# Gated linear-attention layer then sliding-window attention layer for prompt and sample tokens

A Trainium2 kernel in Tile, and a series of changes to it. Each change is traced through the code, then its result is given.

Most matrix products run on TensorE in fp16 high and low halves over the three `PASSES`, accumulate in PSUM and are evacuated by ScalarE and VectorE. The first layer works head by head and spills its results to DRAM; `a_out` projects them and adds the residual. The second layer runs in windows numbered n: each holds the projection steps of one (group, chunk), or in the last three windows products of `Pair`, as `fill`, attention steps of earlier chunks as `A` and `B`, and sample-token steps popped from `boundary`. Its output projection forms seven products per pair of chunks in `Pair`, four of them with operands that `sums` builds. Tile hands out slots per tag, and while `pin[0]` is set `order` chains each TensorE instruction behind the previous one.

## The inputs

The reference program's inputs, by name, type and shape:

~~~text
x_prompt: float32 [1, 2048, 1024]
x_sample: float32 [8, 4, 1024]
state_gla: float32 [1, 8, 4, 128, 512]
cache_swa_k: float32 [8, 128, 4, 64]
cache_swa_v: float32 [8, 128, 4, 64]
a_norm: float32 [1, 1024]
a_w_in: float32 [1, 1024, 5136]
a_w_gate2: float32 [1, 16, 512]
a_b_gate: float32 [1, 512]
a_out_norm: float32 [1, 512]
a_w_out: float32 [1, 2048, 1024]
kv_norm: float32 [1024]
w_k: float32 [1024, 256]
w_v: float32 [1024, 256]
k_norm: float32 [64]
b_norm: float32 [1, 1024]
b_w_in: float32 [1, 1024, 4096]
b_q_norm: float32 [1, 64]
b_sinks: float32 [1, 32]
b_w_out: float32 [1, 2048, 1024]
~~~

## The kernel

This version passes the check below. Parts that the changes do not touch are left out, as marked.

~~~python
from contextlib import ExitStack
import numpy as np
import concourse.bass as bass
import concourse.tile as tile
from concourse import mybir
from concourse.masks import make_identity
F32 = mybir.dt.float32
F16 = mybir.dt.float16
BF16 = mybir.dt.bfloat16
U8 = mybir.dt.uint8
AF = mybir.ActivationFunctionType
ALU = mybir.AluOpType
AX = mybir.AxisListType
PSUM = bass.MemoryType.PSUM
DRAM = bass.MemoryType.DRAM
P = 128
D = 1024
SEQ = 2048
NCH = SEQ // P
NBL = 4
KT = D // P
AH, DK, DV = 4, 128, 512
RANK = 16
HD = 64
NKV = 4
GRP = 8
NS, TS = 8, 4
SMP = NS * TS
WIN = 128
PAST = 4096
EPS = 1e-6
BW = 2048
LEVELS = (64, 32, 16, 8, 4, 2, 1)
SU = 1024.0
SW = 1024.0
DESC = 1.0 / (SU * SW)
SQ = 64.0
SST = 1.0
SOG = 16.0
OSC = 1.0 / (SOG * SW)
SWB = 256.0
OSCB = 1.0 / (4.0 * SWB)
OA = SQ * SST
VB = 8.0
PB = 1024.0
NW = 12
NG = 2
SMC = 3
NV = 5
KL = 5
QL = 9
PR = (1, 4, 2, 0)
class Ctx:
    pass
def build(tc, i, o):
    nc = tc.nc
    ctx = ExitStack()
    with ctx:
        cp = ctx.enter_context(tc.tile_pool(name="cp", bufs=1))
        sb = ctx.enter_context(tc.tile_pool(name="sb", bufs=2))
        ps = ctx.enter_context(tc.tile_pool(name="ps", bufs=1, space=PSUM))
        dr = ctx.enter_context(tc.tile_pool(name="dr", bufs=1, space=DRAM))
        _body(tc, nc, cp, sb, ps, dr, i, o)
def _body(tc, nc, cp, sb, ps, dr, i, o):
    uniq = [0]
    def nm(s):
        uniq[0] += 1
        return f"{s}_{uniq[0]}"
    def T(tag, shape, dt, bufs=None):
        return sb.tile(shape, dt, tag=tag, name=nm(tag), **({} if bufs is None else {"bufs": bufs}))
    def PT(tag, shape, dt=F32, bufs=1):
        return ps.tile(shape, dt, tag=tag, name=nm(tag), bufs=bufs)
    def C(tag, shape, dt):
        return cp.tile(shape, dt, tag=tag, name=tag)
    pin = [False, None]
    def order(x):
        if pin[0] and pin[1] is not None:
            tc.add_manual_dep(x.ins, pin[1].name, mybir.DependencyInfo(mybir.DependencyClass.NoSync, mybir.DependencyReason.DATA), reason="order")
        pin[1] = x.ins
        return x
    def mm(*a, **k):
        return order(nc.tensor.matmul(*a, **k))
    def tp(*a):
        return order(nc.tensor.transpose(*a))
    def later(dst, src, q=nc.sync):
        tc.keep_in_program_order(q.dma_start(dst, src))
# ... lines 87 to 104 left out
    dve.memset(one_b, 1.0)
    def gain(t, src, load):
        load(t, src.rearrange("(k p) -> p k", p=P))
        dve.tensor_scalar(t, t, SW, None, ALU.mult)
# ... lines 109 to 112 left out
    hsd = dr.tile([SMP, D], F32, tag="hsd", name="hsd")
    rtd = dr.tile([P, NCH, 4, HD], F32, tag="rtd", name="rtd")
    ogd = [dr.tile([P, 2, BW], F16, tag=f"ogd{c}", name=f"ogd{c}") for c in range(NCH)]
    ogd2 = [dr.tile([P, 2, 2, D], F16, tag=f"oge{c}", name=f"oge{c}") for c in range(NCH)]
    wfd = [dr.tile([P, 8, 2, 512], F16, tag=f"wf{n}", name=f"wf{n}") for n in range(7)]
    ud = [dr.tile([P, 2, D], F16, tag=f"ud{c}", name=f"ud{c}") for c in range(NCH - 4, NCH)]
    hd = [dr.tile([P, D], F32, tag=f"hd{c}", name=f"hd{c}") for c in range(NCH)]
    def weave(main, fill):
        main, fill = list(main), list(fill)
        done = 0
        for n, f in enumerate(main):
            f()
            upto = len(fill) * (n + 1) // len(main)
            for g in fill[done:upto]:
                g()
            done = upto
        for g in fill[done:]:
            g()
    def run(steps):
        for f in steps:
            f()
# ... lines 134 to 137 left out
    def behind(steps, n):
        def one(f):
            with tc.high_priority(offset=-n):
                f()
# ... lines 142 to 148 left out
    def split(dst, src, sc=None, eng=dve):
        hi, lo = dst
        if sc is None:
            act(hi, src, AF.Copy)
            eng.tensor_tensor(lo, src, hi, ALU.subtract)
        else:
            act(hi, src, AF.Copy, scale=sc)
            dve.scalar_tensor_tensor(lo, src, sc, hi, ALU.mult, ALU.subtract)
    class Unit:
        def __init__(self, parts, ncol, gs, kts, groups=0):
            self.ncol, self.t, self.pre, self.groups = ncol, None, None, groups
            self.parts, self.gs, self.kts = parts, gs, list(kts)
        def steps(self):
            if self.pre is not None:
                return [self.fetch]
            return [lambda half=half: self.load(half) for half in range(2)]
        def convert(self, half, dst):
# ... lines 166 to 181 left out
            for n in range(nk):
                d = slice(n * ncol, (n + 1) * ncol)
                k = self.kts[half * nk + n]
                split((dst(0)[:, d], dst(1)[:, d]), raw[:, d], gs[:, k : k + 1])
        def load(self, half):
            if self.t is None:
                self.t = T("W", [P, 2, 1024], F16, NW)
            self.convert(half, lambda hl: self.t[:, hl, half * 512 : half * 512 + 512])
        def prepare(self):
            uniq[0] += 1
            self.pre = dr.tile([P, 2, 1024], F16, tag=f"pre{uniq[0]}", name=f"pre{uniq[0]}")
            def one(half):
                t = T("pst", [P, 2, 512], F16, 2)
                self.convert(half, lambda hl: t[:, hl])
                nc.gpsimd.dma_start(self.pre[:, :, half * 512 : half * 512 + 512], t)
            return behind([lambda half=half: one(half) for half in range(2)], 200)
        def fetch(self):
            self.t = T("W", [P, 2, 1024], F16, NW)
            nc.sync.dma_start(self.t, self.pre)
        def __call__(self, k, hl, s):
            return self.t.rearrange("p z (k c) -> p z k c", c=self.ncol)[:, hl, k, s]
    ALL = slice(0, None)
# ... lines 204 to 210 left out
        def steps(self):
            return [f for u in self.units for f in u.steps()]
        def prepare(self):
            return [f for u in self.units for f in u.prepare()]
        def __call__(self, kt, hl, s=ALL):
            return self.units[kt // self.per](kt % self.per, hl, s)
        def cols(self, n):
            return [lambda kt, hl, x=x: self(kt, hl, slice(x * P, (x + 1) * P)) for x in range(n)]
    PASSES = ((0, 0), (0, 1), (1, 0))
    def proj_steps(out, lhs, rhs, nk, per=4):
        todo = [(k, n, a, b) for k in range(nk) for n, (a, b) in enumerate(PASSES)]
        box = []
        def step(part):
            if not box:
                box.append(out())
            for k, n, a, b in part:
                mm(box[0], lhs(k, a), rhs(k, b), start=k == 0 and n == 0, stop=k == nk - 1 and n == 2)
        return [lambda part=todo[x : x + per]: step(part) for x in range(0, len(todo), per)], box
    def norm_T(xh, n, dst, both=False, flat=False):
        junk = T("og", [P, 512], BF16, 1)
        ss = T("ss", [P, 3], F32, 4)
        act(junk[:n], xh[0], AF.Square, accum_out=ss[:n, 0:1])
        if both:
            junk = T("S", [P, 512], F32, 1)
            dve.tensor_tensor_reduce(junk, xh[1], xh[1], 1.0, 0.0, ALU.mult, ALU.add, ss[:, 1:2])
        else:
            act(junk[:n], xh[1], AF.Square, accum_out=ss[:n, 1:2])
        dve.tensor_tensor(ss[:n, 2:3], ss[:n, 0:1], ss[:n, 1:2], ALU.add)
        r = rsqrt(ss[:n, 2:3], n, 1.0 / D / SU / SU, EPS / SU / SU)
        xt = [T("ogT", [P, D], F16, 2) for _ in range(2)]
        for half in range(2):
            cs = slice(half * 512, half * 512 + 512)
            if both is None:
                pool.tensor_scalar(xh[half], xh[half], r[:n, 0:1], None, ALU.mult)
                split((xt[0][:n, cs], xt[1][:n, cs]), xh[half], eng=pool)
            else:
                split((xt[0][:n, cs], xt[1][:n, cs]), xh[half], r[:n, 0:1])
        for hl in range(2):
            if flat:
                nc.sync.dma_start(dst(hl), xt[hl][:n])
            else:
                nc.sync.dma_start(dst(hl), xt[hl][:n], transpose=True)
# ... lines 253 to 304 left out
    def glow_u(j):
        glow(uT[j], 512, gl[:, j])
# ... lines 307 to 326 left out
    class Blk:
        def __init__(self, h, j, w):
            self.h, self.j, self.w = h, j, w
            self.v, self.sg = {}, {}
# ... lines 331 to 334 left out
                def fin(at=at, box=box):
                    t = T(at + "T", [P, 512], F32, 1)
                    act(t, box[0], AF.Copy, scale=DESC * SQ)
                    setattr(self, at, t)
                out += st + [fin]
            def lg():
                self.bt = T("bt", [P, 512], F32, 2)
                logs(gl[:, self.j], self.h, 512, rmask, self.bt)
# ... lines 343 to 353 left out
            def fin():
                for at, t in zip("qk", pt):
                    x = T(at + "T", [P, 512], F32, 1)
                    act(x, t, AF.Copy, scale=DESC * SQ)
                    setattr(self, at, x)
                self.bt = T("bt", [P, 512], F32, 2)
                logs(gl[:, 0], self.h, 512, rmask, self.bt)
# ... lines 361 to 366 left out
                def fin(which=which, box=box):
                    if which == 0:
                        v = T("v", [P, 2, 512], F16, 4)
                        split((v[:, 0], v[:, 1]), box[0], DESC * SQ)
                        self.v[c] = v
                    else:
                        s = T("sg", [P, 512], F32, 4)
                        act(s, box[0], AF.Tanh, scale=0.5 * DESC)
                        dve.scalar_tensor_tensor(s, s, 1.0, box[0], ALU.add, ALU.mult)
                        self.sg[c] = s
                out += st + [fin]
            return out
        def level_steps(self):
            def diag():
                S = self.S = T("S", [P, 512], F32, 1)
                Sv = S.rearrange("p (c t) -> p c t", t=P)
                E = T("E", [P, 512], F32, 2)
                dve.tensor_tensor(E, self.q, self.k, ALU.mult)
                X = T("X", [P, 2, 512], F16, 2)
# ... lines 386 to 391 left out
            def level(li, m):
                bt, S, qT, kT = self.bt, self.S, self.q, self.k
                NB = 256 // m
                btv = bt.rearrange("p (B z m) -> p B z m", z=2, m=m)
                ref = btv[:, :, 0, m - 1 : m].to_broadcast([P, NB, m])
                E = T("E", [P, 512], F32, 2)
# ... lines 398 to 410 left out
                X = T("X", [P, 2, 512], F16, 2)
# ... lines 412 to 428 left out
        def decay_steps(self):
            def qe_():
# ... lines 431 to 434 left out
                dve.tensor_tensor(E0, E0, self.q, ALU.mult)
                qe = self.qe = T("qe", [P, 2, 512], F16, NG)
                split((qe[:, 0], qe[:, 1]), E0)
            def ke_():
                E1 = T("E", [P, 512], F32, 2)
# ... lines 440 to 444 left out
                split((kx[:, 0], kx[:, 1]), E1)
                ke = self.ke = T("ke", [P, 2, 512], F16, NG)
                nc.sync.dma_start(ke.rearrange("p a (c d) -> p (a c) d", d=P), kx.rearrange("p a x -> p (a x)"), transpose=True)
            def sh_():
                Sh = self.Sh = T("Sh", [P, 2, 512], F16, NG)
                split((Sh[:, 0], Sh[:, 1]), self.S, SST / (SQ * SQ))
            return behind([qe_, ke_, sh_], 300)
        def chunk_steps(self, c):
            s = slice(c * P, (c + 1) * P)
            h, j = self.h, self.j
            first = j == 0 and c == 0
            last = j == NBL - 1 and c == 3
            box = {}
            def kv():
                v = self.v[c]
                pkv = PT("kv", [P, 512])
                for n, (a, b) in enumerate(PASSES):
                    mm(pkv, self.ke[:, a, s], v[:, b], start=n == 0, stop=n == 2)
                sn = T("st", [P, 512], F32, 2)
                box["old"] = state[0]
                if first:
# ... lines 466 to 469 left out
            def out():
                v = self.v[c]
                po = box["po"] = PT("o", [P, 512], bufs=2)
                for n, (a, b) in enumerate(PASSES):
                    mm(po, self.Sh[:, a, s], v[:, b], start=n == 0, stop=first and n == 2)
                if not first:
                    sh = box["old"][1]
                    for n, (a, b) in enumerate(PASSES):
                        mm(po, self.qe[:, a, s], sh[:, b], start=False, stop=n == 2)
            def upd():
                sn = box["sn"]
# ... lines 481 to 488 left out
            def norm():
# ... lines 490 to 494 left out
                r = rsqrt(ss[:, 0:1], P, k2 / DV, k2 * EPS * OA * OA * DK)
                dve.scalar_tensor_tensor(og, po, r[:, 0:1], self.sg[c], ALU.mult, ALU.mult)
            return behind([kv, out, upd, norm], -20) + [lambda: spill_og(box["og"], ogd[j * 4 + c], h, pool)]
    state = [None]
    def spill_og(og, dst, h, eng):
        ot = T("ogT", [P, 2, 512], F16, 2)
        split((ot[:, 0], ot[:, 1]), og, eng=eng)
        nc.sync.dma_start(dst[:, :, h * 512 : (h + 1) * 512], ot)
    def spill_halves(og, c, g):
        ot = T("ogT", [P, 2, 512], F16, 2)
        split((ot[:, 0], ot[:, 1]), og, eng=pool)
        nc.sync.dma_start(ogd2[c].rearrange("p a k x -> p (a k) x")[:, :, g * 256 : (g + 1) * 256], ot.rearrange("p a (k x) -> p (a k) x", k=2))
    def sproj_steps(tiles, nk, act_hi_lo, kts=None, bank=("pj", 2)):
        box = []
        kts = kts or list(range(nk))
        def one(x, w):
            if x % 8 == 0:
                n = min(8, len(tiles) - x)
                box.append(PT(bank[0], [P, 512], bufs=bank[1])[:, : n * 2 * SMP].rearrange("p (x z t) -> p x z t", z=2, t=SMP))
            out = box[x // 8][:, x % 8]
            a_ = act_hi_lo()
            for k in range(nk):
                wide = lambda: mm(out, w(k, 0), a_[:, kts[k]], start=k == 0, stop=k == nk - 1)
                if k == 0:
                    wide()
                mm(out[:, 0, :], w(k, 1), a_[:, kts[k], 0, :], start=False, stop=False)
                if k > 0:
                    wide()
        def total(dst, x0, x1, scale):
            for a in range(x0, x1, 1):
                if a == x0 or a % 8 == 0:
                    b = min(x1, a // 8 * 8 + 8)
                    src = box[a // 8][:, a % 8 : b - a // 8 * 8]
                    d = dst[:, a - x0 : b - x0]
                    act(d, src[:, :, 1], AF.Copy, scale=scale)
                    dve.scalar_tensor_tensor(d, src[:, :, 0], scale, d, ALU.mult, ALU.add)
        return [lambda x=x, w=w: one(x, w) for x, w in enumerate(tiles)], total
    def silu2(g):
        t = T("sq2", [P, 4, SMP], F32, 1)
        act(t, g, AF.Tanh, scale=0.5 * DESC)
        dve.scalar_tensor_tensor(g, t, 1.0, g, ALU.add, ALU.mult)
    ogTs = [None]
    class SampleA:
        def __init__(self, h, w):
            self.h, self.w = h, w
        def proj_steps(self):
            w = self.w
            st, total = sproj_steps([w.q, w.k] + w.v.cols(4) + w.g.cols(4), KT, lambda: uTs)
            def fin():
                self.qkv = T("sqk", [P, 6, SMP], F32, 1)
                total(self.qkv, 0, 6, DESC * SQ)
                self.sg = T("ssg", [P, 4, SMP], F32, 1)
                total(self.sg, 6, 10, 1.0)
                silu2(self.sg)
            if self.h == 0:
                st.append(lambda: glow(uTs, SMP, gls))
            return st + [fin]
        def steps(self):
            h = self.h
# ... lines 554 to 557 left out
            def dup3(t, src):
                split((t[:, 0], t[:, 1]), src.unsqueeze(1).to_broadcast([P, 3, SMP]))
                return t
            def diag():
                if h == 0:
                    ogTs[0] = T("ogTs", [P, 16, 2, SMP], F16, 1)
                bx["bt"] = T("sbt", [P, SMP], F32, 1)
                logs(gls, h, SMP, rms, bx["bt"])
                qs, ks = self.qkv[:, 0, :], self.qkv[:, 1, :]
                S = bx["S"] = T("S", [96, SMP], F32, 1)
                X0 = dup3(T("ssm", [P, 2, 3, SMP], F16, 1), ks)
                X1 = dup3(T("sq2", [P, 2, 3, SMP], F16, 1), qs)
                pd = PT("lev", [P, 512])
                for n, (a, b) in enumerate(PASSES):
                    mm(pd[:96, :SMP], f(X0, a), X1[:, b, 0, :], start=n == 0, stop=n == 2)
                dve.tensor_tensor(S, pd[:96, :SMP], id3, ALU.mult)
            def level(li, m):
# ... lines 575 to 579 left out
                E = T("k1", [P, SMP], F32, 2)
# ... lines 581 to 586 left out
                X = dup3(T("ssm", [P, 2, 3, SMP], F16, 1), E)
                pl = PT("lev", [P, 512])
                pv = pl[:96, :16].rearrange("p (B m) -> p B m", m=m)
                for n, (a, b) in enumerate(PASSES):
                    mm(pv, f(X, a), vw(X[:, b, 0, :])[:, :, 1, :], start=n == 0, stop=n == 2)
                dve.copy_predicated(vw(S)[:, :, 1, :], lvs[:, li, :].rearrange("p (B m) -> p B m", m=m), pv)
            def mid():
                bt, S = bx["bt"], bx["S"]
                qs, ks = self.qkv[:, 0, :], self.qkv[:, 1, :]
                Sh = bx["Sh"] = T("Sh", [96, SMP], F16, NG)
                act(Sh, S, AF.Copy, scale=SST / (SQ * SQ))
                dve.scalar_tensor_tensor(Sh[32:64], S[32:64], SST / (SQ * SQ), Sh[32:64], ALU.mult, ALU.subtract)
                E0 = T("k1", [P, SMP], F32, 2)
                act(E0, bt, AF.Exp, scale=1.0 / 16)
# ... lines 601 to 656 left out
            def fin():
                po = bx["po"]
                ob = T("pst", [SMP, 512], F32, 2)
                ss = T("ss", [P, 3], F32, 4)
                act(ob, po, AF.Square, accum_out=ss[:SMP, 0:1])
                k2 = (2.0 / (DESC * SOG)) ** 2
                r = rsqrt(ss[:SMP, 0:1], SMP, k2 / DV, k2 * EPS * OA * OA * DK)
                dve.tensor_scalar(ob, po, r[:SMP, 0:1], None, ALU.mult)
                pt = PT("tr", [P, 4, SMP], bufs=2)
                for x in range(4):
                    tp(pt[:, x, :], ob[:, x * P : (x + 1) * P], idf[:SMP, :SMP])
                sg = self.sg
                dve.tensor_tensor(sg, pt, sg, ALU.mult)
                split((ogTs[0][:, h * 4 : h * 4 + 4, 0, :], ogTs[0][:, h * 4 : h * 4 + 4, 1, :]), sg)
            return [diag, lambda: level(0, 2), lambda: level(1, 1), mid, stack] + [lambda b=b: seq(b) for b in range(NS)] + [fin]
    def out_w(w, half, gs):
        return Cols(w, half * 512, 512, gs, 4)
# ... lines 674 to 685 left out
        def steps(self):
            return [f for w in self.kv + [self.q, self.g] for f in w.steps()]
        def prepare(self):
            return [f for w in self.kv + [self.q, self.g] for f in w.prepare()]
    gw = [GroupW(g) for g in range(NKV)]
    tags = ["pst"]
    UP = [4 * (m // 2) + m % 2 for m in range(8)]
    def form_steps(m):
        b, f = {}, {}
        def load():
            for n, (r, z) in enumerate(((0, 0), (0, 1), (1, 0), (1, 1))):
                t = T(("wraw", "wraw", "qT", "kT")[n], [P, 512], F32, 3 if n < 2 else 1)
                k = UP[m] + 2 * r
                nc.sync.dma_start(t, i["b_w_out"][0][k * P : (k + 1) * P, z * 512 : z * 512 + 512])
                b[r, z] = t
            f[0], f[3], f[5] = b[0, 0], b[1, 0], b[1, 1]
        def put(n):
            def sub(x, y):
                t = T("sth", [P, 512], F32, 2)
                pool.tensor_tensor(t, x, y, ALU.subtract)
                f[n] = t
            if n == 2:
                sub(b[0, 1], b[0, 0])
            elif n == 1:
                sub(b[1, 1], f[2])
            elif n == 4:
                sub(b[1, 1], b[0, 1])
            elif n == 6:
                sub(b[1, 0], f[1])
            t = T(tags[0], [P, 2, 512], F16, 2)
            tags.append(tags.pop(0))
            split((t[:, 0], t[:, 1]), f[n], SWB)
            nc.gpsimd.dma_start(wfd[n][:, m], t)
# ... lines 719 to 770 left out
    for n, (h, j) in enumerate(blocks):
# ... lines 772 to 803 left out
        else:
            for c in range(3):
# ... lines 806 to 811 left out
                weave(cur.vg_steps(c + 1, (0, 1) if n else (1,)), mix(cur.chunk_steps(c) + lv[(0,3,6)[c]:(3,6,8)[c]], sparts[(0,3,7)[c]:(3,7,99)[c]]) + more)
                if j == NBL - 2 and h + 1 < AH and c == 0:
                    hw[h + 1] = head_weights(h + 1)
                    for u in hw[h + 1].qk:
# ... lines 816 to 818 left out
        if n == 0:
# ... lines 820 to 866 left out
            dve.tensor_scalar(sinkr, psk, 8.0, None, ALU.mult)
        prev_tail = cur.chunk_steps(3) + (nxt.decay_steps() if nxt else [])
        if j == NBL - 1:
            sparts = samp.steps()
            prev_tail += sparts[:4]
            del sparts[:4]
            if nxt is None:
                prev_tail += sparts
        cur = nxt
    def a_out(c):
        ot, hs = [], []
        def load():
            for q in range(4):
                ot.append(box_o["first"][:, q] if c == 0 else T(("sg", "v")[c % 2], [P, 8, P], F16, 4))
                nc.sync.dma_start(ot[q], ogd[c][:, q % 2, q // 2 * D : q // 2 * D + D], transpose=True)
        def fin(half, pp):
            cs = slice(half * 512, half * 512 + 512)
            xr = T("X", [P, 512], F32, 2)
            nc.sync.dma_start(xr, i["x_prompt"][0, c * P : (c + 1) * P, cs])
            h = T(("E", "st")[half], [P, 512], F32, 2)
            dve.scalar_tensor_tensor(h, pp, OSC, xr, ALU.mult, ALU.add)
            nc.sync.dma_start(hd[c][:, cs], h)
            hs.append(h)
            if half == 0:
                return
            cc = c % 4
            if c >= NCH - 4:
                norm_T(hs, P, lambda hl: ud[cc][:, hl], flat=True)
                return
            if cc == 0:
                uT[c // 4] = T("uT", [P, KT, 2, 512], F16, 4)
            u = uT[c // 4]
            norm_T(hs, P, lambda hl: u[:, :, hl, cc * P : (cc + 1) * P])
        out = []
        for half, w in enumerate((wo, wo1)):
            st, box = proj_steps(lambda half=half: PT(("pj", "o")[half], [P, 512], bufs=2), lambda k, a: ot[k // 8 * 2 + a][:, k % 8, :], w, 16)
            out.append(st + [lambda half=half, box=box: fin(half, box[0])])
        return load, out
    def out_sample(tiles, half, finish_s, kts=None, sc=OSC):
        st, total = sproj_steps(tiles, len(kts or range(16)), lambda: ogTs[0], kts, (("lev", "kv")[half], 1))
        def fin():
            t = T("ssg", [P, 4, SMP], F32, 1)
            total(t, 0, 4, sc)
            pt = PT("tr", [SMP, 512], bufs=2)
            for x in range(4):
                tp(pt[:, x * P : (x + 1) * P], t[:, x, :], idf)
            finish_s(half, pt)
        return st + [fin]
    def a_finish_s(half, pt):
        cs = slice(half * 512, half * 512 + 512)
        xr = T("X", [SMP, 512], F32, 2)
        nc.sync.dma_start(xr, xs_in[:, cs])
        h = T("st", [SMP, 512], F32, 2)
        dve.tensor_tensor(h, pt, xr, ALU.add)
        nc.sync.dma_start(hsd[:, cs], h)
        if half == 1:
            h0 = T("E", [SMP, 512], F32, 2)
            nc.sync.dma_start(h0, hsd[:, :512])
            norm_T((h0, h), SMP, lambda hl: uTs[:, :, hl, :])
    aout = [a_out(c) for c in range(NCH)]
    tail = NCH - 2
    lead = 4
    few = 2
    each = (len(prep) - 3 * few) // (tail - lead + 1) + 1
    aout[0][0]()
    todo = []
    for c in range(lead):
        todo += [aout[c + 1][0]] + mix(aout[c][1][0] + aout[c][1][1], some(few if c else 0))
    weave(prev_tail, todo)
    tags += ["qe", "ke", "Sh"]
    for c in range(lead, tail):
        aout[c + 1][0]()
        weave(aout[c][1][0] + aout[c][1][1], some(each))
        if c == 7:
            for half, w in enumerate((wo, wo1)):
                run(out_sample(w.cols(4), half, a_finish_s))
    def rope_mul(eng, t1, t2, src, ct, st):
        H2 = HD // 2
        sh = list(src.shape)
        hs = [sh[0], sh[1], H2]
        eng.tensor_tensor(t1, src, ct.unsqueeze(1).to_broadcast(sh), ALU.mult)
        eng.tensor_tensor(t2[:, :, :H2], src[:, :, H2:], st[:, :H2].unsqueeze(1).to_broadcast(hs), ALU.mult)
        eng.tensor_tensor(t2[:, :, H2:], src[:, :, :H2], st[:, H2:].unsqueeze(1).to_broadcast(hs), ALU.mult)
    h3 = lambda t: t.rearrange("p (h d) -> p h d", d=HD)
    Vall = T("rmask", [P, NV, 2, HD], F16, 1)
    Vt = [Vall[:, n] for n in range(NV)]
    Kd = [dr.tile([P, NKV, 2, P], F16, tag=f"Kd{c}", name=f"Kd{c}") for c in range(NCH)]
    Vd = [dr.tile([P, NKV, 2, HD], F16, tag=f"Vd{c}", name=f"Vd{c}") for c in range(NCH)]
    skvd = dr.tile([P, NKV, SMP], F32, tag="skvd", name="skvd")
    KK = T("lvm", [P, NKV, 2, P], F16, 1)
    Kring = T("gl", [P, 2, 5, P], F16, 1)
    pool.memset(KK[:, :, 1, HD:], 0.0)
    class BBlk:
        def __init__(self, g, c, w, prev):
            self.g, self.c, self.w = g, c, w
            self.prev = prev if c > 0 else None
        def steps(self):
# ... lines 964 to 966 left out
            lhs = lambda k, a: u[:, k, a, ts]
            qst, qb = proj_steps(lambda: PT("pj", [P, 512], bufs=2), lhs, w.q, KT, 2)
            if g == 0:
                kst, kb = proj_steps(lambda: PT("tr", [P, 512], bufs=2), lhs, kvw, KT, 2)
            else:
                kst, kb = [], []
            gst, gb = proj_steps(lambda: PT("tr" if g else "pj", [P, 512], bufs=2), lhs, w.g, KT, 2)
            def q_norm():
                ss = T("ss9", [P, 8], F32, 2)
# ... lines 976 to 989 left out
            def k_norm():
# ... lines 991 to 997 left out
                V = T("w2", [P, NKV, 2, HD], F16, 1)
# ... lines 999 to 1015 left out
            def k_fetch():
                V = Vt[(g * NCH + c) % NV]
# ... lines 1018 to 1026 left out
            def q_split():
# ... lines 1028 to 1030 left out
                Q = self.Q = T("X", [P, GRP, P], F16, 2)
# ... lines 1032 to 1098 left out
            def first():
                weights()
                values(0)
# ... lines 1102 to 1107 left out
    class SampleB:
        def __init__(self, g, w):
            self.g, self.w = g, w
        def proj_steps(self):
            w = self.w
            first = [x for v in w.kv for x in v.cols(NKV)]
            st, total = sproj_steps(w.q.cols(4) + w.g.cols(4) + first, KT, lambda: uTs)
            def fin():
                if first:
                    t = T("sq1", [P, NKV, SMP], F32, 1)
                    total(t, 8, 12, 1.0)
                    nc.sync.dma_start(skvd, t)
                self.qk = T("sqk", [P, 5, SMP], F32, 1)
                nc.sync.dma_start(self.qk[:, 0, :], skvd[:, self.g])
                total(self.qk[:, 1:], 0, 4, 1.0)
                self.sg = T("ssg", [P, 4, SMP], F32, 1)
                total(self.sg, 4, 8, 1.0)
                silu2(self.sg)
            return st + [fin]
        def steps(self):
# ... lines 1128 to 1155 left out
            def norm_k():
# ... lines 1157 to 1167 left out
                KK = bx["KK"] = T("sKK", [N, 2, HD], F16, 1)
# ... lines 1169 to 1176 left out
            def split_q():
# ... lines 1178 to 1181 left out
                QL = bx["QLs"] = T("Sh", [N, GRP, HD], F16, NG)
# ... lines 1183 to 1194 left out
            def norm_3():
                QL = bx["QLs"]
# ... lines 1197 to 1202 left out
            def cache():
# ... lines 1204 to 1207 left out
                KC = bx["KC"] = T("ke", [P, NS, 2, HD], F16, NG)
                split((KC[:, :, 0], KC[:, :, 1]), kc, eng=pool)
                VC = bx["VC"] = T("ke", [P, NS, 2, HD], F16, NG)
                act(vc, vc, AF.Copy, scale=VB)
                split((VC[:, :, 0], VC[:, :, 1]), vc, eng=pool)
            def cache_2():
                KC = bx["KC"]
# ... lines 1215 to 1242 left out
            def att_2(tq):
                sm = bx["sm"]
                pP = PT("tr", [P, 2, P], bufs=2)
                tp(pP[:, 0, :], sm[:, :P], idf)
                tp(pP[:SMP, 1, :], sm[:, P:], idf)
                sp = T("spp", [P, 2, P], F32, 1)
                act(sp[:, 0], pP[:, 0, :], AF.Copy)
                act(sp[:SMP, 1], pP[:SMP, 1, :], AF.Copy)
                Pc = T("ogT", [P, 2, 2, 4, GRP, TS], F16, 2)
                r4 = lambda t: t.rearrange("p (b r t) -> p b r t", r=GRP, t=TS)
                split((Pc[:, 0, 0], Pc[:, 0, 1]), r4(sp[:, 0]), eng=pool)
# ... lines 1254 to 1256 left out
            def att_3(tq):
                Pc, VC, Vn = bx["Pc"], bx["VC"], bx["Vn"]
                pO = PT("kv", [P, GRP // 2, 4, TS])
                for b4 in range(4):
                    b = tq * 4 + b4
# ... lines 1262 to 1269 left out
                tk = slice(tq * 16, tq * 16 + 16)
                dve.scalar_tensor_tensor(of, pO.rearrange("p x b t -> p x (b t)"), 2.0**-22, self.sg[:, :, tk], ALU.mult, ALU.mult)
                split((smo[0][:, g * 4 : g * 4 + 4, 0, tk], smo[0][:, g * 4 : g * 4 + 4, 1, tk]), of)
            return [norm, square, norm_k, norm_q, split_q, norm_2, norm_3, cache, cache_2] + [lambda tq=tq, f=f: f(tq) for tq in range(2) for f in (att, att_2, att_3)]
    aout[NCH - 1][0]()
    weave(aout[tail][1][0] + aout[tail + 1][1][0], some(99))
    run(gw[0].kv[0].steps() + gw[0].q.steps())
    weave(aout[tail][1][1] + aout[tail + 1][1][1], [])
    run(gw[0].g.steps())
    uT[NBL - 1] = T("uT", [P, KT, 2, 512], F16, 4)
    for c in range(4):
# ... lines 1281 to 1283 left out
    ORDER = "AffffffffBfAfffffffAfffAfBffff"
    PRODS = (("pj", 0), ("pj", 3), ("o", 2), ("tr", 1), ("tr", 4), ("o", 5), ("pj", 6))
# ... lines 1286 to 1297 left out
    BUFS = {"v": 4, "sg": 4, "wraw": 3, "qT": 1, "kT": 1, "S": 1, "og": 1, "lvm": 1}
    RAW = ("v", "sg") * 4 + ("sth", "pst") * 2
    FORM = ("X", "ogT", "X", "ogT", "qe", "ke", "qe", "ke")
    TEMP = ("wraw", "bt", "wraw", "bt", "wraw", "og", "qT", "S")
    turn = {"raw": 0, "form": 0, "temp": 0}
    def ring(kind, tags_, shape, dt):
        tag = tags_[turn[kind] % len(tags_)]
        turn[kind] += 1
        return T(tag, shape, dt, BUFS.get(tag, 2))
    class Pair:
        def __init__(self, p):
            self.p, self.r, self.l = p, {}, {}
        def load(self, x):
            first = (("og", "lvm"), ("qT", "kT"), ("bt", "bt"), ("S", "qe"))[x]
            ts = [T(tag, [P, 8, P], F16, BUFS.get(tag, 2)) if self.p == 0 else ring("raw", RAW, [P, 8, P], F16) for tag in first]
            self.fetch(x, ts)
            self.r[x] = ts
            if x != 2:
                self.l.setdefault({0: 0, 1: 1, 3: 6}[x], ts)
        def fetch(self, x, ts):
            for hl in range(2):
                nc.sync.dma_start(ts[hl], ogd2[2 * self.p + x // 2][:, hl, x % 2], transpose=True)
        def sums(self):
            v2 = lambda t: t.rearrange("p k t -> p (k t)")
            a = {}
            def whole(x, z):
                if self.p == 0:
                    tag = ("E", "wraw", "wraw", "wraw")[x]
                    t = T(tag, [P, 512], F32, BUFS.get(tag, 2))
                else:
                    t = ring("temp", TEMP, [P, 512], F32)
                hi, lo = (v2(q)[:, z * 512 : z * 512 + 512] for q in self.r[x])
                dve.tensor_tensor(t, hi, lo, ALU.add)
                a[x, z] = t
            def put(n, z, t):
                if z == 0:
                    own = {2: ("ke", "ke"), 3: ("qe", "X"), 4: ("X", "st"), 5: ("sg", "sg")}[n]
                    self.l[n] = [T(tag, [P, 8, P], F16, BUFS.get(tag, 2)) if self.p == 0 else ring("form", FORM, [P, 8, P], F16) for tag in own]
                split([v2(q)[:, z * 512 : z * 512 + 512] for q in self.l[n]], t)
            def one(z):
                whole(3, z)
                whole(2, z)
                dve.tensor_tensor(a[3, z], a[3, z], a[2, z], ALU.add)
                put(2, z, a[3, z])
            def two(z):
                whole(0, z)
                dve.tensor_tensor(a[2, z], a[0, z], a[2, z], ALU.subtract)
                dve.tensor_tensor(a[0, z], a[3, z], a[0, z], ALU.subtract)
                put(3, z, a[0, z])
            def three(z):
                put(4, z, a[2, z])
            def four(z):
                whole(1, z)
                dve.tensor_tensor(a[1, z], a[1, z], a[0, z], ALU.subtract)
                put(5, z, a[1, z])
            if self.p == 0:
                return [lambda f=f, z=z: f(z) for z in range(2) for f in (one, two, three, four)]
            return [lambda f=f, z=z: f(z) for f in (one, two, three, four) for z in range(2)]
        def add(self, tag, pp, t):
            d = T(tag, [P, 512], F32, BUFS.get(tag, 2))
            dve.scalar_tensor_tensor(d, pp, OSCB, t, ALU.mult, ALU.add)
            return d
        def y(self, c, half, pp, t):
            cs = slice(half * 512, half * 512 + 512)
            hr = T("E", [P, 512], F32, 2)
            nc.sync.dma_start(hr, hd[c][:, cs])
            dve.tensor_tensor(hr, hr, t, ALU.add)
            nc.sync.dma_start(o["y"][0, c * P : (c + 1) * P, cs], self.add("st", pp, hr))
        def steps(self, n):
            tag, w = PRODS[n]
            c0, c1 = 2 * self.p, 2 * self.p + 1
            todo = [(k, a, b) for k in range(8) for a, b in PASSES]
            box = []
            def step(part):
                if not box:
                    box.append(PT(tag, [P, 512], bufs=2))
                for x in part:
                    k, a, b = todo[x]
                    mm(box[0], self.l[n][a][:, k, :], wf[w](k, b), start=x == 0, stop=x == 23)
            def fin():
                pp = box[0]
                if n == 0:
                    self.s1 = T("Sh", [P, 512], F32, 2)
                    act(self.s1, pp, AF.Copy, scale=OSCB)
                elif n == 1:
                    self.y(c0, 0, pp, self.s1)
                elif n == 2:
                    self.p5 = pp
                elif n == 3:
                    self.u2 = self.add("lvm", pp, self.s1)
                    self.v = self.add("E", self.p5, self.u2)
                elif n == 4:
                    self.u3 = self.add("kT", pp, self.u2)
                    self.y(c1, 1, pp, self.v)
                elif n == 5:
                    self.y(c0, 1, pp, self.v)
                else:
                    self.y(c1, 0, pp, self.u3)
            return [lambda x=x: step(range(x, x + 4)) for x in range(0, 24, 4)] + [fin]
    def b_finish_s(half, pt):
        cs = slice(half * 512, half * 512 + 512)
        hr = T("E", [SMP, 512], F32, 2)
        nc.sync.dma_start(hr, hsd[:, cs])
        y = T("st", [SMP, 512], F32, 2)
        dve.tensor_tensor(y, pt, hr, ALU.add)
        nc.sync.dma_start(o["ys"].flatten_outer_dims()[:, cs], y)
    blks = []
    parts = {}
    boundary = []
    pairs = [Pair(p_) for p_ in range(NCH // 2)]
    TOT = NKV * NCH
    trickle, summing = [], []
    def s_out(half):
        cols = [slice(z * P, (z + 1) * P) for z in range(4)]
        right = [k + 2 for k in UP]
        fs, kts = ((0, 2, 5), UP + UP + right) if half else ((0, 3), UP + right)
        return out_sample([lambda k, hl, z=z: wf[fs[k // 8]](k % 8, hl, z) for z in cols], half, b_finish_s, kts, OSCB)
    for t in range(-3, NKV * NCH):
        fill = []
        n = t + 3
        if n < NKV * NCH:
            g, c = divmod(n, NCH)
            blk = BBlk(g, c, gw[g], blks[-1] if c else None)
            blks.append(blk)
            fill = blk.steps()
            parts[n] = blk.attend_steps()
            if c == (SMC if g + 1 < NKV else 0):
                sm = SampleB(g, gw[g])
                boundary += [lambda sm=sm: run(sm.proj_steps())] + sm.steps()
        elif n < NKV * NCH + 3:
            fill = (pairs[0].steps(0) + pairs[0].steps(1), pairs[1].steps(0) + pairs[1].steps(1), s_out(0) + pairs[0].steps(2))[n - TOT]
        lists = {
            "A": list(parts[t + 1][0]) if t + 1 in parts else [],
            "B": list(parts.pop(t)[1]) if t in parts else [],
        }
        nf = ORDER.count("f")
        seen = done = 0
        for x in ORDER:
            if x == "f":
                seen += 1
                upto = len(fill) * seen // nf
                run(fill[done:upto])
                done = upto
                if trickle and seen % 3 == 0:
                    trickle.pop(0)()
                if boundary and seen == 7 and n > TOT - NCH + 3:
                    boundary.pop(0)()
                if summing and seen % 6 == 3:
                    summing.pop(0)()
            elif lists[x]:
                lists[x].pop(0)()
        if n < NKV * NCH and c == 12:
            if g + 1 < NKV:
                run(gw[g + 1].steps())
        if n == TOT - 8:
            t_ = T("uT", [P, 8, 8, P], F16, 4)
            for x in range(4):
                pr = pairs[x // 2]
                pr.l[x % 2] = [t_[:, 2 * x], t_[:, 2 * x + 1]]
                pr.fetch(x % 2, pr.l[x % 2])
        if n in (TOT - 6, TOT - 3):
            run(quarters(wform_big, {TOT - 6: 0, TOT - 3: 2}[n]))
        if n == TOT - 4:
            run(quarters(wform, 3))
        if n == TOT - 1:
            trickle += [lambda x=x: pairs[0].load(x) for x in (3, 2, 0, 1)] + quarters(wform_big, 1)
        if n == TOT:
            trickle += quarters(wform, 4) + quarters(wform, 5)
            summing += pairs[0].sums()
        if n == TOT + 1:
            trickle += quarters(wform_big, 6)
        if boundary:
            boundary.pop(0)()
    for n, (od, ca) in enumerate((("cks", "cache_swa_k"), ("cvs", "cache_swa_v"))):
        later(o[od][:, : WIN - TS], i[ca][:, TS:])
    pin[0] = False
    for n, od in enumerate(("cks", "cvs")):
        for b in range(NS):
            nc.sync.dma_start(o[od][b, WIN - TS :], kvS[b * TS : (b + 1) * TS, n])
    run(trickle + summing)
    for p_ in range(NCH // 2):
        more = []
        if p_ + 1 < NCH // 2:
            nxt = pairs[p_ + 1]
            ld, sm = [lambda x=x, nxt=nxt: nxt.load(x) for x in (2, 3, 0, 1)], nxt.sums()
            more = ld[:2] + sm[:2] + ld[2:3] + sm[2:6]
        weave([f for n in range((3, 2, 0)[min(p_, 2)], 7) for f in pairs[p_].steps(n)], more)
        if more:
            run(ld[3:] + sm[6:])
        if p_ == 5:
            run(s_out(1))
def consts():
    lv = np.zeros((P, 7, 64), np.float32)
    s = np.arange(P)
    for n, m in enumerate(LEVELS):
        for t in range(64):
            lv[:, n, t] = (s // (2 * m) == t // m) & (s % (2 * m) < m)
    half = HD // 2
    inv = (np.float64(10000.0) ** (-(np.arange(half, dtype=np.float32) / np.float32(half)).astype(np.float64))).astype(np.float32)
    def tables(pos):
        ang = (pos.astype(np.float32)[:, None] * inv[None, :]).astype(np.float32)
        c, s = np.cos(ang), np.sin(ang)
        return np.stack([np.concatenate([c, c], 1), np.concatenate([-s, s], 1)]).astype(np.float32)
    rope = tables(np.arange(SEQ)).reshape(2, NCH, P, HD).transpose(0, 2, 1, 3)
    t = np.arange(P)[:, None]
    k = np.arange(P)[None, :]
    madd = np.stack([np.where(k >= t, 0.0, -1e30), np.where(k <= t, 0.0, -1e30)], 1).astype(np.float32)
    s3 = np.arange(96)[:, None] % SMP
    t2 = np.arange(16)[None, :]
    lvs = np.stack([(s3 // 4 == t2 // 2) & (s3 % 4 < 2), (s3 // 2 == t2) & (s3 % 2 < 1)], 1).astype(np.float32)
    p = np.arange(P)
    smask = np.zeros((P, 2, 160), np.float32)
    for tq in range(2):
        b = tq * 4 + p // 32
        tt = p % TS
        old = np.arange(P)[None, :] >= tt[:, None]
        n = np.arange(SMP)[None, :]
        new = (n // TS == b[:, None]) & (n % TS <= tt[:, None])
        smask[:, tq] = np.where(np.concatenate([old, new], 1), 0.0, -1e30)
    return {
        "c_lvl": lv,
        "c_rope": np.ascontiguousarray(rope),
        "c_lvs": lvs,
        "c_id3": np.tile(np.eye(SMP, dtype=np.float32), (3, 1)),
        "c_bm": np.tile((np.arange(SMP)[:, None] // TS == np.arange(NS)[None, :]).astype(np.float32), (3, 1)),
        "c_bmq": np.tile((np.arange(SMP)[None, :] // TS == np.arange(NS)[:, None]).astype(np.float32), (P, 1, 1)),
        "c_smask": smask,
        "c_sel": ((p // TS) % GRP == np.arange(GRP)[:, None]).astype(np.float32),
        "c_madd": madd,
        "c_rope_s": tables(PAST + np.tile(np.arange(TS), NS)),
    }
_INS = [
# ... lines 1530 to 1534 left out
_OUTS = [
# ... lines 1536 to 1544 left out
def kernel(**inputs):
# ... lines 1546 to 1552 left out
    for name, a in feed.items():
        arrays[f"in_{name}_dram"] = a
        i[name] = nc.dram_tensor(f"in_{name}_dram", a.shape, mybir.dt.from_np(a.dtype), kind="ExternalInput").ap()
    for name, shape in _OUTS:
        o[name] = nc.dram_tensor(f"out_{name}_dram", shape, F32, kind="ExternalOutput").ap()
# ... lines 1558 to 1562 left out
~~~

## The check

Each version is built for the chip and then run in the instruction-level simulator with its race detector on. The run must end, and the outputs must be finite and agree with the reference within bounds. A version can fail by a data race (a PSUM bank conflict among them), a semaphore race, a deadlock, NaN or inf, wrong values, a read of memory that it has not written, or a refusal by the build. The simulator fills memory that was never written with NaN and refuses most reads of bytes that still belong to an earlier tile. Tile gives a tile its slot at its first write; tiles of one tag take their slots in the order in which the code first writes them, while other ready work may be reordered; a deadlock over slots is found when the kernel is built.

## Change 1, to the kernel above

~~~diff
--- before.py
+++ after.py
@@ -903,7 +903,7 @@
             out.append(st + [lambda half=half, box=box: fin(half, box[0])])
         return load, out
     def out_sample(tiles, half, finish_s, kts=None, sc=OSC):
-        st, total = sproj_steps(tiles, len(kts or range(16)), lambda: ogTs[0], kts, (("lev", "kv")[half], 1))
+        st, total = sproj_steps(tiles, len(kts or range(16)), lambda: ogTs[0], kts, (("kv", "lev")[half], 1))
         def fin():
             t = T("ssg", [P, 4, SMP], F32, 1)
             total(t, 0, 4, sc)
@@ -1331,7 +1331,7 @@
                 a[x, z] = t
             def put(n, z, t):
                 if z == 0:
-                    own = {2: ("ke", "ke"), 3: ("qe", "X"), 4: ("X", "st"), 5: ("sg", "sg")}[n]
+                    own = {2: ("ke", "ke"), 3: ("qe", "X"), 4: ("X", "ogT"), 5: ("ogT", "sg")}[n]
                     self.l[n] = [T(tag, [P, 8, P], F16, BUFS.get(tag, 2)) if self.p == 0 else ring("form", FORM, [P, 8, P], F16) for tag in own]
                 split([v2(q)[:, z * 512 : z * 512 + 512] for q in self.l[n]], t)
             def one(z):
@@ -1440,8 +1440,6 @@
                 done = upto
                 if trickle and seen % 3 == 0:
                     trickle.pop(0)()
-                if boundary and seen == 7 and n > TOT - NCH + 3:
-                    boundary.pop(0)()
                 if summing and seen % 6 == 3:
                     summing.pop(0)()
             elif lists[x]:
~~~

The change swaps the `kv` and `lev` banks in `out_sample`, moves two operand tiles of the first pair to `ogT`, and removes the extra `boundary` pop inside late windows. Two things are to be checked: whether the two `ogT` slots can hold parts of `l[4]` and `l[5]` beside that tag's other users, and whether the remaining pops issue `att_3` before `s_out(0)` reads its result.

`own` gives `l[4]` and `l[5]` one of the two `ogT` slots each. `summing` is filled at `n == TOT` and popped at `seen` 3, 9, 15 and 21, so `three(0)` and `four(0)` take both in window 65. Only `steps(4)` and `steps(5)`, in the closing loop, release them, so every `Pc` must be written earlier.

At n = 48 `boundary` still holds 3 steps of group 2 and receives 16. One pop per window puts `att(1)`, `att_2(1)` and `att_3(1)` at the ends of windows 64, 65 and 66. The second `Pc` therefore finds `ogT` taken, and `att_3(1)` follows `s_out(0) + pairs[0].steps(2)`.

`VC` keeps one of two `ke` slots until `att_3(1)`, while `put(2, ...)` needs both for `l[2]`. The matmuls of `steps(2)` wait for `l[2]`, and `order` chains those of `att_3(1)` behind them: a closed circle. The single `ssg` slot closes another: `self.sg` holds it for `att_3(1)`, whose matmuls follow the transposes of `out_sample`'s `fin`, which needs it. `s_out(0)` would also read unwritten results, but the build stops first.

Verdict: it deadlocks.

Result: the version deadlocked.

~~~text
DeadlockException: Deadlock detected!
Tile ke_5143_30977 (needed by I-30979, InstTensorTensor from kernel.py::153) is waiting for a slot of tag 'ke' of pool 'sb' (bufs=2); all of that tag's slots are held by ke_4948_29819, ke_5142_30976.
Tile kv_5188_31331 (needed by I-31332, InstMatmult from kernel.py::82) is waiting for a slot of tag 'kv' of pool 'ps' (bufs=1); all of that tag's slots are held by kv_5181_31184.
Tile ssg_5190_31363 (needed by I-31364, InstActivation from kernel.py::529) is waiting for a slot of tag 'ssg' of pool 'sb' (bufs=1); all of that tag's slots are held by ssg_4652_28113.
Tile ogT_5180_31178 (needed by I-31181, InstMemset from kernel.py::1254) is waiting for a slot of tag 'ogT' of pool 'sb' (bufs=2); all of that tag's slots are held by ogT_5161_31072, ogT_5173_31156.
[cut]
~~~

## Change 2, to the kernel above

~~~diff
--- before.py
+++ after.py
@@ -1350,8 +1350,6 @@
                 whole(1, z)
                 dve.tensor_tensor(a[1, z], a[1, z], a[0, z], ALU.subtract)
                 put(5, z, a[1, z])
-            if self.p == 0:
-                return [lambda f=f, z=z: f(z) for z in range(2) for f in (one, two, three, four)]
             return [lambda f=f, z=z: f(z) for f in (one, two, three, four) for z in range(2)]
         def add(self, tag, pp, t):
             d = T(tag, [P, 512], F32, BUFS.get(tag, 2))
@@ -1377,7 +1375,7 @@
             def fin():
                 pp = box[0]
                 if n == 0:
-                    self.s1 = T("Sh", [P, 512], F32, 2)
+                    self.s1 = T("st", [P, 512], F32, 2)
                     act(self.s1, pp, AF.Copy, scale=OSCB)
                 elif n == 1:
                     self.y(c0, 0, pp, self.s1)
~~~

The change gives the first pair's `sums` the step order of the other pairs and moves `s1` from tag `Sh` to `st`. Two things are to be checked: whether the three `wraw` slots suffice for the `whole` tiles live together in the new order, and whether the two `st` slots can serve `s1` of both early pairs, the first pair's `l[4]` and the output tiles of `y`.

`one(0)` and `one(1)` write four `wraw` tiles, `a[3, 0]`, `a[2, 0]`, `a[3, 1]` and `a[2, 1]`, over three slots. The fourth waits for `two(0)`, the last reader of `a[3, 0]`. `two(0)` needs `a[0, 0]` in `E` and `l[3]` in `qe` and `X`, nothing of `one(1)`, and Tile may run ready work ahead of the waiting write. `two(1)` then releases `a[3, 1]` for the `og` tile of `last`, which in turn frees a slot for `whole(1, 0)`. Three slots suffice. Both `E` slots stay with `a[0, 0]` and `a[0, 1]` until `four(0)` and `four(1)` subtract them; neither subtraction waits for an `st` tile, so pair 1's `y` and `b_finish_s` get `E` for `hr`.

The `st` tiles that the printed lines show come in this order: pair 0's `s1` and `y` in window 64, pair 1's `s1` and `y` in window 65, `l[4][1]` and the tile of `b_finish_s` in window 66. Pair 1's `s1` keeps one slot until its `steps(3)`, so pair 1's `y` waits for pair 0's `s1`, last read by `u2` in pair 0's `steps(3)`. That product reads `l[3]`, and `u2` lies in `lvm`; neither asks for `st`. The freed slot serves `y`, then `l[4][1]`. `s_out(0)` holds one `tr` slot, but `u2` frees the other for `steps(4)`, whose matmuls release `l[4][1]` for `b_finish_s`.

Verdict: it passes the check.

Result: the version passed the check.

## Change 3, to the kernel above

~~~diff
--- before.py
+++ after.py
@@ -510,7 +510,7 @@
         def one(x, w):
             if x % 8 == 0:
                 n = min(8, len(tiles) - x)
-                box.append(PT(bank[0], [P, 512], bufs=bank[1])[:, : n * 2 * SMP].rearrange("p (x z t) -> p x z t", z=2, t=SMP))
+                box.append(PT("pj", [P, 512], bufs=2)[:, : n * 2 * SMP].rearrange("p (x z t) -> p x z t", z=2, t=SMP))
             out = box[x // 8][:, x % 8]
             a_ = act_hi_lo()
             for k in range(nk):
@@ -899,7 +899,7 @@
             norm_T(hs, P, lambda hl: u[:, :, hl, cc * P : (cc + 1) * P])
         out = []
         for half, w in enumerate((wo, wo1)):
-            st, box = proj_steps(lambda half=half: PT(("pj", "o")[half], [P, 512], bufs=2), lambda k, a: ot[k // 8 * 2 + a][:, k % 8, :], w, 16)
+            st, box = proj_steps(lambda: PT("pj", [P, 512], bufs=2), lambda k, a: ot[k // 8 * 2 + a][:, k % 8, :], w, 16)
             out.append(st + [lambda half=half, box=box: fin(half, box[0])])
         return load, out
     def out_sample(tiles, half, finish_s, kts=None, sc=OSC):
~~~

The change makes `sproj_steps` always accumulate in `pj`, leaving its `bank` argument unused, and makes both halves of `a_out` use `pj` instead of `pj` and `o`. Two things are to be checked: whether each `fin` in `a_out` can release its `pj` slot without waiting on later pinned matmuls, and whether `out_sample` finds a free `pj` slot beside the `Pair` products in both `s_out` calls.

Each half of `a_out` issues 48 matmuls and then its `fin`. The only reader of `pp` there is one `dve.scalar_tensor_tensor` into `h`, which needs `xr` from a DMA and one of two `E` or `st` slots. The `h` tiles are released through `norm_T`, which transposes by `nc.sync` DMA and not by `tp`. With two `pj` slots a new tile needs one of the earlier two back, and their `fin` steps are already issued. That also covers the tail, where chunks 14 and 15 run half 0 and then half 1: their half-0 tiles fill both `E` slots, and no third is asked for before `norm_T`.

The two `out_sample` calls after chunk 7 each take one `pj` tile, which `total` empties. Each `s_out` has four tiles, hence one box. Before window 66 the last `pj` tiles are pair 1's `steps(0)` and `steps(1)`, evacuated into `Sh` and by `y`; `steps(2)` uses `o`. `total` needs `ssg`, which `att_3(1)` left in window 59. `s_out(1)` follows pair 5's products, whose `fin` steps are all issued, and precedes pair 6's. No release of `pj` waits on a later matmul.

Verdict: it passes the check.

Result: the version passed the check.
